# A change to a kernel

A Trainium2 kernel in Tile. Each change is traced through the code before it is run; then its result is given, and at the end why.

## The inputs

From the reference program:

~~~python
D_MODEL = 2048
BATCH = 1
SEQ = 256
DEPTH = 1
N_META = 16
BLOCK_Q = 128
ATT_HEAD_DIM = 64
ATT_V_DIM = 2 * ATT_HEAD_DIM
ATT_WIDTH = D_MODEL // 2
N_ATT_HEADS = ATT_WIDTH // ATT_V_DIM
CONV_WIDTH = D_MODEL // 2
CONV_K = 3
N_BRANCH = 2
QK_WIDTH = N_ATT_HEADS * 2 * ATT_HEAD_DIM
IN_WIDTH = 3 * QK_WIDTH + 3 * CONV_WIDTH
D_FF = ((8 * D_MODEL // 3 + 255) // 256) * 256
RMS_EPS = 1e-6
NEG_INF = -1e30
kernel_name = "hybrid_diffattn_shortconv_macaron"
_drawn_inputs = setup_inputs
def setup_inputs(seed: int = 0) -> dict:
    key = jax.random.key(seed)
    ks = jax.random.split(key, 24)
    D, F = D_MODEL, D_FF
    def nrm(k, shape, scale):
        return jax.random.normal(k, shape, jnp.float32) * scale
    def gain(k, shape):
        return 1.0 + 0.02 * jax.random.normal(k, shape, jnp.float32)
    return {
        "x": nrm(ks[0], (BATCH, SEQ, D), 1.0),
        "meta_tokens": nrm(ks[1], (N_META, D), 1.0),
        "norm_ffn1": gain(ks[2], (DEPTH, D)),
        "ffn1_w_gu": nrm(ks[3], (DEPTH, D, 2 * F), D ** -0.5),
        "ffn1_w_down": nrm(ks[4], (DEPTH, F, D), F ** -0.5),
        "norm_mix": gain(ks[5], (DEPTH, D)),
        "w_in": nrm(ks[6], (DEPTH, D, IN_WIDTH), D ** -0.5),
        "conv_w": nrm(ks[7], (DEPTH, CONV_K, CONV_WIDTH), CONV_K ** -0.5),
        "lambda_q1": nrm(ks[8], (DEPTH, ATT_HEAD_DIM), 0.1),
        "lambda_k1": nrm(ks[9], (DEPTH, ATT_HEAD_DIM), 0.1),
        "lambda_q2": nrm(ks[10], (DEPTH, ATT_HEAD_DIM), 0.1),
        "lambda_k2": nrm(ks[11], (DEPTH, ATT_HEAD_DIM), 0.1),
        "subln": gain(ks[12], (DEPTH, ATT_V_DIM)),
        "w_branch": nrm(ks[13], (DEPTH, N_BRANCH, ATT_WIDTH, D), ATT_WIDTH ** -0.5),
        "w_gate": nrm(ks[14], (DEPTH, D, N_BRANCH * D), D ** -0.5),
        "w_out": nrm(ks[15], (DEPTH, D, D), D ** -0.5),
        "norm_ffn2": gain(ks[16], (DEPTH, D)),
        "ffn2_w_gu": nrm(ks[17], (DEPTH, D, 2 * F), D ** -0.5),
        "ffn2_w_down": nrm(ks[18], (DEPTH, F, D), F ** -0.5),
        "norm_final": gain(ks[19], (D,)),
    }
def setup_inputs(seed=0):
    import zlib
    import numpy as np
    out = dict(_drawn_inputs(seed))
    spreads = {}
    factors = {'norm_ffn1': 5.104,
     'norm_mix': 2.727,
     'lambda_k1': 8.0,
     'lambda_q2': 8.0,
     'subln': 8.0,
     'norm_ffn2': 8.0,
     'norm_final': 2.911}
    for name, (base, spread) in spreads.items():
        noise = np.random.default_rng([zlib.crc32(name.encode()), seed]).standard_normal(out[name].shape)
        drawn = base * np.exp(spread * noise) if base else spread * noise
        out[name] = __import__('jax').numpy.asarray(drawn.astype(out[name].dtype))
    for name, factor in factors.items():
        out[name] = (out[name] * factor).astype(out[name].dtype)
    return out
~~~

## The kernel

This version passes the check below. Parts that the changes do not touch are left out, as marked.

~~~python
import math
from contextlib import ExitStack
import concourse.bass as bass
import concourse.tile as tile
from concourse import mybir
from concourse._compat import with_exitstack
from concourse.masks import make_identity
F32 = mybir.dt.float32
F32R = mybir.dt.float32r
AF = mybir.ActivationFunctionType
ALU = mybir.AluOpType
AX = mybir.AxisListType
P = 128
D = 2048
SEQ = 256
NMETA = 16
T = SEQ + NMETA
F = 5632
DC = D // P
GC = 4
GW = GC * P
W2 = D // 2
NH = 8
HD = 64
EPS = 1e-6
NEG = -1e30
LAM_INIT = 0.8 - 0.6 * math.exp(-0.3 * 0)
KB = 2
W_BUFS = 3
SCRATCH = 4096
N_EV = 8
ST_BUFS = 4
LB = 2
N_ACT = 26
EVICT_AT = 1
WARM = 6
HOLD = 3
LATER_AT = (4, 5)
MIXED = "DDDSDSDS"
SHORT = "DDDSDS"
@with_exitstack
def decoder_layer(ctx: ExitStack, tc: tile.TileContext, t, out):
    nc = tc.nc
    const = ctx.enter_context(tc.tile_pool(name="const", bufs=1))
    wpool = ctx.enter_context(tc.tile_pool(name="w", bufs=W_BUFS))
    apool = ctx.enter_context(tc.tile_pool(name="a", bufs=N_ACT))
    tmp = ctx.enter_context(tc.tile_pool(name="tmp", bufs=2))
    psum = ctx.enter_context(tc.tile_pool(name="ps", bufs=8, space=bass.MemoryType.PSUM))
    def bank(name):
        return psum.tile([P, 512], F32, tag="acc", name=name)
    def wide(shape, name):
        return tmp.tile(shape, F32, tag="wide", bufs=3, name=name)
    def ev(shape, name):
        return tmp.tile(shape, F32, tag="ev", bufs=N_EV, name=name)
    ident = const.tile([P, P], F32, name="ident")
    make_identity(nc, ident)
    warm = bank("warm")
    for _ in range(WARM):
        nc.tensor.matmul(warm[:, :P], ident, ident, start=True, stop=True)
    grow = const.tile([DC, P], F32, name="grow")
    nc.scalar.dma_start(out=grow, in_=t["norm_ffn1"][0].rearrange("(c p) -> c p", p=P))
    x = t["x"][0]
    xm = [apool.tile([NMETA, W2], F32, tag="act", name=f"xm{q}") for q in range(2)]
    xin = [[apool.tile([P, W2], F32, tag="act", name=f"xin{q}{i}") for i in range(2)] for q in range(2)]
    def load_x(k):
        q, cs = k // 2, slice(k % 2 * GW, (k % 2 + 1) * GW)
        for i in range(2):
            nc.sync.dma_start(out=xin[q][i][:, cs], in_=x[i * P : (i + 1) * P, k * GW : (k + 1) * GW])
    load_x(0)
    for q in range(2):
        nc.scalar.dma_start(out=xm[q], in_=t["meta_tokens"][:, q * W2 : (q + 1) * W2])
    NV = 2 * DC + 3 * NH + 1
    vrows = const.tile([NV, P], F32, name="vrows")
    G_MIX, G_FFN2, G_CONV, G_SUB = 0, DC, 2 * DC, NV - 1
    def load_gain(g0, src):
        nc.gpsimd.dma_start(out=vrows[g0 : g0 + DC, :], in_=src.rearrange("(c p) -> c p", p=P))
    load_gain(G_MIX, t["norm_mix"][0])
    load_gain(G_FFN2, t["norm_ffn2"][0])
# ... lines 79 to 82 left out
    lamv = const.tile([P, 4, HD], F32, name="lamv")
    for i, n in enumerate(("lambda_q1", "lambda_k1", "lambda_q2", "lambda_k2")):
        nc.gpsimd.dma_start(out=lamv[:, i, :], in_=t[n][0:1, :].to_broadcast([P, HD]))
    ones = const.tile([P, P], F32, name="ones")
    nc.vector.memset(ones, 1.0)
    mask = const.tile([P, T], F32, name="mask")
# ... lines 89 to 100 left out
    gain1 = const.tile([P, DC], F32, name="gain1")
    nc.vector.tensor_copy(gain1, gp[:, :DC])
    vec = const.tile([P, NV], F32, name="vec")
    def col(i):
        return vec[:, i : i + 1]
    lam = const.tile([P, 1], F32, name="lam")
    subg = const.tile([P, 1], F32, name="subg")
    def make_vec():
        vp = bank("vp")
        nc.tensor.transpose(vp[:, :NV], vrows, ident[:NV, :NV])
        nc.vector.tensor_copy(vec, vp[:, :NV])
    def make_lam():
        lprod = tmp.tile([P, 2, HD], F32, tag="lprod", bufs=1, name="lprod")
        nc.vector.tensor_mul(lprod, lamv[:, 0:4:2, :], lamv[:, 1:4:2, :])
        ldot = const.tile([P, 2], F32, name="ldot")
        nc.vector.tensor_reduce(out=ldot, in_=lprod, axis=AX.X, op=ALU.add)
        lexp = const.tile([P, 2], F32, name="lexp")
        nc.scalar.activation(lexp, ldot, AF.Exp)
        nc.vector.tensor_sub(lam, lexp[:, 0:1], lexp[:, 1:2])
        nc.vector.tensor_scalar_add(lam, lam, LAM_INIT)
        nc.vector.tensor_scalar_mul(subg, col(G_SUB), 1.0 - LAM_INIT)
    sF = [apool.tile([P, GC, T], F32, tag="act", name=f"s{g}") for g in range(DC // GC)]
    def s(c, t0, t1=T):
        return sF[c // GC][:, c % GC, t0:t1]
    class Act:
        def __init__(self, name, chunks, width):
            self.width = width
            self.tiles = [
                apool.tile([P, 2, 2, width], F32R, tag="act", name=f"{name}{g}") for g in range(chunks // 2)
            ]
        def both(self, c, t0, t1):
            return self.tiles[c // 2][:, c % 2, :, t0:t1]
        def part(self, c, lo, t0, t1):
            return self.tiles[c // 2][:, c % 2, lo, t0:t1]
    def split(act, g, src):
        for k in range(2):
            tl, f = act.tiles[2 * g + k], src[:, 2 * k : 2 * k + 2, :]
            nc.scalar.copy(out=tl[:, :, 0, :], in_=f)
            nc.vector.tensor_sub(tl[:, :, 1, :], f, tl[:, :, 0, :].bitcast(F32))
    def gain_split(h, c, gain):
        w = h.width
        hi, lo = h.part(c, 0, 0, w), h.part(c, 1, 0, w)
        a = nc.scalar.mul(hi, s(c, T - w), gain)
        b = nc.vector.scalar_tensor_tensor(
            out=lo, in0=s(c, T - w), scalar=gain, in1=hi.bitcast(F32), op0=ALU.mult, op1=ALU.subtract
        )
        return a.ins, b.ins
    class Norm:
        def __init__(self, n0, name):
            self.n0, self.name, self.ssq = n0, name, None
        def add(self, c):
            first = self.ssq is None
            if first:
                self.ssq = tmp.tile([P, T], F32, tag="ssq", name="ssq")
            sq = self.ssq if first else tmp.tile([P, T], F32, tag="sq", name="sq")
            nc.scalar.activation(sq[:, self.n0 :], s(c, self.n0), AF.Square)
            if not first:
                self.last = nc.vector.tensor_add(self.ssq[:, self.n0 :], self.ssq[:, self.n0 :], sq[:, self.n0 :])
        def end(self):
            n0 = self.n0
            ps = bank("ssq_ps")
            nc.tensor.matmul(ps[:, n0:T], ones, self.ssq[:, n0:], start=True, stop=True)
            ms = tmp.tile([P, T], F32, tag="ms", bufs=1, name="ms")
            nc.vector.tensor_scalar(ms[:, n0:], ps[:, n0:T], 1.0 / D, EPS, op0=ALU.mult, op1=ALU.add)
            self.rstd = tmp.tile([P, T], F32, tag="rstd", name="rstd")
            rsqrt(self.rstd[:, n0:], ms[:, n0:], [P, T - n0], self.name)
        def end_tok(self):
            ms = const.tile([P, 2], F32, name="tms" + self.name)
            for i in range(2):
                ps = bank("ssq_ps")
                nc.tensor.matmul(
                    ps[:, :1], self.ssq[:, NMETA + i * P : NMETA + (i + 1) * P], ones[:, 0:1], start=True, stop=True
                )
                nc.vector.tensor_scalar(ms[:, i : i + 1], ps[:, :1], 1.0 / D, EPS, op0=ALU.mult, op1=ALU.add)
            self.rtok = const.tile([P, 2], F32, name="rtok" + self.name)
            rsqrt(self.rtok, ms, [P, 2], "t" + self.name)
    def rsqrt(out_, ms, shape, name):
        a = tmp.tile([P, T], F32, tag="rsa", bufs=1, name="rsa" + name)[:, : shape[1]]
        nc.scalar.activation(a, ms, AF.Sqrt)
        nc.vector.reciprocal(out_, a)
        nc.vector.tensor_mul(a, out_, out_)
        nc.vector.tensor_mul(a, a, ms)
        nc.vector.tensor_scalar(a, a, -0.5, 1.5, op0=ALU.mult, op1=ALU.add)
        nc.vector.tensor_mul(out_, out_, a)
    pending = []
    side = []
    def linear(act, chunks, w, k0, c0, t0, t1, name, evict, before=None, side_at=(5, 9, 13)):
        n = t1 - t0
        kb = KB
        nl = kb if before is not None else LB * kb
        acc = [bank(f"{name}_{j}") for j in range(GC)]
        for b in range(0, len(chunks), kb):
            blk = chunks[b : b + kb]
            r0 = (k0 + blk[0]) * P
            wh = wpool.tile([P, kb, GW], F32R, tag="wh", name="wh")
            wl = wpool.tile([P, kb, GW], F32R, tag="wl", name="wl")
            m = len(blk)
            if b % nl == 0:
                st = wpool.tile([P, LB * kb, GW], F32, tag="st", bufs=ST_BUFS, name="st")
                ml = min(nl, len(chunks) - b)
                nc.sync.dma_start(
                    out=st[:, :ml, :],
                    in_=w[r0 : r0 + ml * P, c0 : c0 + GW].rearrange("(c p) f -> p c f", p=P),
                )
            sw = st[:, b % nl : b % nl + m, :]
            with ExitStack() as order:
                if before is not None:
                    for ins in before(blk):
                        order.enter_context(tc.issue_after(ins))
                nc.scalar.copy(out=wh[:, :m, :], in_=sw)
                nc.vector.tensor_sub(wl[:, :m, :], sw, wh[:, :m, :].bitcast(F32))
            for i, c in enumerate(blk):
                first, last = b + i == 0, b + i == len(chunks) - 1
                for j in range(GC):
                    a, f = acc[j][:, :n], slice(j * P, (j + 1) * P)
                    if 2 * n <= 512:
                        nc.tensor.matmul(acc[j][:, : 2 * n], wh[:, i, f], act.both(c, t0, t1), start=first, stop=False)
                    else:
                        nc.tensor.matmul(a, wh[:, i, f], act.part(c, 0, t0, t1), start=first, stop=False)
                        nc.tensor.matmul(a, wh[:, i, f], act.part(c, 1, t0, t1), start=False, stop=False)
                    nc.tensor.matmul(a, wl[:, i, f], act.part(c, 0, t0, t1), start=False, stop=last)
                if b + i == EVICT_AT:
                    flush()
                if b + i in side_at and side:
                    side.pop(0)()
        flush()
        pending.append(lambda: evict(acc))
    def total(ps, n):
        if 2 * n > 512:
            return ps[:, :n]
        b = ev([P, SEQ], "half")
        nc.scalar.copy(out=b[:, :n], in_=ps[:, n : 2 * n])
        nc.vector.tensor_add(b[:, :n], ps[:, :n], b[:, :n])
        return b[:, :n]
    def flush():
        while pending:
            pending.pop(0)()
    ng = F // GW
    halves = [list(range(0, (ng + 1) // 2)), list(range((ng + 1) // 2, ng))]
    def gate_up(h, half, w_gu, norm, n0, before=None):
        n = T - n0
        m = Act("m", len(half) * GC, n)
        for gi, g in enumerate(half):
            sg = wide([P, GC, T], "sg")
            def gate(pg, sg=sg):
                rstd = norm.rstd[:, n0:]
                for j in range(GC):
                    gs = ev([P, 2, T], "gs")
                    gt, sgm = gs[:, 0, :], gs[:, 1, :]
                    nc.vector.tensor_mul(gt[:, :n], total(pg[j], n), rstd)
                    nc.scalar.activation(sgm[:, :n], gt[:, :n], AF.Sigmoid)
                    nc.vector.tensor_mul(gt[:, :n], gt[:, :n], rstd)
                    nc.vector.tensor_mul(sg[:, j, :n], gt[:, :n], sgm[:, :n])
            def up(pu, sg=sg, gi=gi):
                for j in range(GC):
                    nc.vector.tensor_mul(sg[:, j, :n], total(pu[j], n), sg[:, j, :n])
                split(m, gi, sg[:, :, :n])
            linear(h, list(range(DC)), w_gu, 0, g * GW, 0, n, "pg", gate, before=before)
            before = None
            linear(h, list(range(DC)), w_gu, 0, F + g * GW, 0, n, "pu", up)
        return m
    class Chain:
        def __init__(self, engine):
            self.engine, self.last = engine, None
        def __getattr__(self, name):
            f = getattr(self.engine, name)
            def run(*a, **k):
                r = f(*a, **k)
                if self.last is not None:
                    tc.add_manual_dep(
                        r.ins,
                        self.last.name,
                        mybir.DependencyInfo(mybir.DependencyClass.NoSync, mybir.DependencyReason.DATA),
                        reason="chain",
                    )
                self.last = r.ins
                return r
            return run
    dve = Chain(nc.vector)
    todo = []
    class Pairs:
        def __init__(self, name, kinds):
            self.kinds, self.tiles, self.f = kinds, [], {}
            for g, kind in enumerate(kinds):
                if kind == "D":
                    self.tiles.append(apool.tile([P, 2, 2, SEQ], F32R, tag="act", name=f"{name}{g}"))
                else:
                    a = apool.tile([P, 2, 4, P], F32R, tag="act", name=f"{name}a{g}")
                    b = apool.tile([P, 2, 4, P], F32R, tag="act", name=f"{name}b{g}")
                    self.tiles.append((a, b))
        def part(self, c, lo, i):
            g, k = c // 2, c % 2
            if self.kinds[g] == "S":
                return self.block(g, (1, 0, 2, 3)[2 * k + i], lo)
            return self.tiles[g][:, k, lo, i * P : (i + 1) * P]
        def block(self, g, n, lo):
            a, b = self.tiles[g]
            return a[:, lo, n, :] if n < 4 else b[:, lo, n - 4, :]
        def combine(self, g, xf, v):
            a, b = self.tiles[g]
            def lo(tl, f):
                nc.scalar.copy(out=tl[:, 0], in_=f)
                v.tensor_sub(tl[:, 1], f, tl[:, 0].bitcast(F32))
            def first():
                v.tensor_sub(xf[:, 4:6, :], xf[:, 0:1, :].to_broadcast([P, 2, P]), xf[:, 1:4:2, :])
                v.tensor_sub(xf[:, 6, :], xf[:, 1, :], xf[:, 5, :])
                v.tensor_sub(xf[:, 7, :], xf[:, 2, :], xf[:, 6, :])
            return [lambda: lo(a, xf[:, 0:4, :]), first, lambda: lo(b, xf[:, 4:8, :])]
        def gained(self, c, gain):
# ... lines 310 to 322 left out
            if k:
                for step in self.combine(g, self.f.pop(g), nc.vector):
                    step()
        def turned(self, g, mt, k):
            pt = bank("mt_ps")
            mixed = self.kinds[g] == "S"
            for c in range(2):
                for i in range(2):
                    at = (1, 0, 2, 3)[2 * c + i] if mixed else 2 * c + i
                    nc.tensor.transpose(
                        pt[:, at * P : (at + 1) * P], mt[:, i, (2 * k + c) * P : (2 * k + c + 1) * P], ident
                    )
            if mixed:
                xf = wide([P, 8, P], "xf")
                nc.scalar.copy(out=xf[:, 0:4, :].rearrange("p a b -> p (a b)"), in_=pt)
                todo.extend(self.combine(g, xf, dve))
                return
            tl, f = self.tiles[g], pt.rearrange("p (c t) -> p c t", c=2)
            nc.scalar.copy(out=tl[:, :, 0, :], in_=f)
            todo.insert(0, lambda: dve.tensor_sub(tl[:, :, 1, :], f, tl[:, :, 0, :].bitcast(F32)))
    class Slot:
        def __init__(self, prep, products, room, after=()):
            self.prep, self.products, self.room, self.after = prep, products, room, list(after)
    def new_w():
        wh = wpool.tile([P, 2, GW], F32R, tag="wh", name="wh")
        wl = wpool.tile([P, 2, GW], F32R, tag="wl", name="wl")
        return wh, wl
    def cast(wt, sw):
        nc.scalar.copy(out=wt[0][:, : sw.shape[1], :], in_=sw)
    def rest(wt, sw):
        m = sw.shape[1]
        dve.tensor_sub(wt[1][:, :m, :], sw, wt[0][:, :m, :].bitcast(F32))
    class Mixed:
        def __init__(self, act, pairs, w, k0, c0, c1, name, evict, steps=(), hold=0):
            self.act, self.w, self.k0, self.c0, self.c1, self.name = act, w, k0, c0, c1, name
            self.kinds = ["D" if hold else act.kinds[g] for g in pairs]
            self.banks, self.count = {}, {}
            for kind in self.kinds:
                for n in ("C11", "C12", "C21") + (("D22",) if kind == "D" else ("P1", "P5", "P6", "P7")):
                    self.count[n] = self.count.get(n, 0) + (6 if kind == "D" else 3)
            self.whole = dict(self.count)
            self.slots = []
            for n, g in enumerate(pairs):
                if self.kinds[n] == "D":
                    self.direct(g, hold if n >= len(pairs) - (hold + 1) // 2 else 0, n == len(pairs) - 1)
                else:
                    self.mixed(g)
            for at, f in steps:
                self.slots[at].after.append(f)
            if hold:
                self.late(evict)
                return
            sl = self.slots
            sl[-3].after.append(lambda: evict.copies(self.banks))
            sl[-2].after.append(lambda: evict.soon(self.banks))
            sl[-1].after.append(lambda: evict.late(self.banks))
        def load(self, g):
            st = wpool.tile([P, 4, GW], F32, tag="st", bufs=ST_BUFS, name="st")
            st4 = st.rearrange("p (c q) f -> p c q f", c=2)
            r0 = (self.k0 + 2 * g) * P
            rows = self.w[r0 : r0 + 2 * P, :].rearrange("(c p) f -> p c f", p=P)
            c0, c1 = self.c0, self.c1
            if c1 == c0 + GW:
                nc.sync.dma_start(out=st4.rearrange("p c q f -> p c (q f)"), in_=rows[:, :, c0 : c0 + 2 * GW])
            else:
                for q, cq in enumerate((c0, c1)):
                    nc.sync.dma_start(out=st4[:, :, q, :], in_=rows[:, :, cq : cq + GW])
            return st
        def product(self, n, lhs, wh, wl):
            if n not in self.banks:
                self.banks[n] = bank(self.name + n)
            ps, count = self.banks[n], self.count
            for x, wt in ((lhs(0), wh), (lhs(1), wh), (lhs(0), wl)):
                nc.tensor.matmul(ps, x, wt, start=count[n] == self.whole[n], stop=count[n] == 1)
                count[n] -= 1
        def direct(self, g, hold, last):
            v = {}
            self.held = getattr(self, "held", [])
            def prep(k):
                if k == 0:
                    v["st"] = self.load(g)
                sw = v["st"][:, 2 * k : 2 * k + 2, :]
                v[k] = new_w()
                cast(v[k], sw)
                rest(v[k], sw)
            def half(k, i, q):
                wh, wl = v[k]
                self.product(
                    ("C11", "C12", "C21", "D22")[2 * i + q],
                    lambda lo: self.act.part(2 * g + k, lo, i),
                    wh[:, q, :], wl[:, q, :],
                )
            def products(k):
                kept = hold and (2 if last else hold - 2) >= 2 - k
                for i in range(2):
                    if i and kept:
                        self.held.append(lambda q: half(k, 1, q))
                        continue
                    for q in range(2):
                        half(k, i, q)
            for k in range(2):
                self.slots.append(Slot(lambda k=k: prep(k), lambda k=k: products(k), 2))
        def mixed(self, g):
            v = {}
            def part(x, n, wt, q):
                self.product(n, lambda lo: self.act.block(g, x, lo), wt[0][:, q, :], wt[1][:, q, :])
            def raw():
                st = v["st"] = self.load(g)
                v["r"], v["a"] = new_w(), new_w()
                ta = v["ta"] = wpool.tile([P, 2, GW], F32, tag="sum", bufs=2, name="ta")
                cast(v["r"], st[:, 0:4:2, :])
                dve.tensor_add(ta, st[:, 0:4:3, :], st[:, 1:2, :].to_broadcast([P, 2, GW]))
                cast(v["a"], ta)
                rest(v["r"], st[:, 0:4:2, :])
            def sums():
                st, ta = v["st"], v["ta"]
                v["b"] = new_w()
                tb = v["tb"] = wpool.tile([P, 2, GW], F32, tag="sum", bufs=2, name="tb")
                dve.tensor_add(tb[:, 0, :], ta[:, 0, :], st[:, 3, :])
                dve.tensor_add(tb[:, 1, :], tb[:, 0, :], st[:, 2, :])
                cast(v["b"], tb)
                rest(v["a"], ta)
            def sums2():
                rest(v["b"], v["tb"])
            def single():
                v["s"] = new_w()
                sw = v["st"][:, 3:4, :]
                cast(v["s"], sw)
                rest(v["s"], sw)
            def p(*xs):
                for x, n, key, q in xs:
                    part(x, n, v[key], q)
# ... lines 455 to 459 left out
            ]
        def late(self, evict):
            def first():
                for q in range(2):
                    evict(0, q, self.banks["C11" if q == 0 else "C12"])
            def second(q):
                for f in self.held:
                    f(q)
                evict(1, q, self.banks["C21" if q == 0 else "D22"])
            self.slots[-1].after += [first, lambda: second(0), lambda: second(1)]
    def stream(linears, ahead=2):
        slots = [x for l in linears for x in l.slots]
        for n in range(ahead):
            slots[n].prep()
        for n, slot in enumerate(slots):
            if n + ahead < len(slots):
                slots[n + ahead].prep()
            slot.products()
            if n == EVICT_AT:
                flush()
            for f in slot.after:
# ... lines 481 to 487 left out
        def copies(self, B):
            self.q1, self.q5 = ev([P, GW], "q1"), ev([P, GW], "q5")
            nc.scalar.copy(out=self.q1, in_=B["P1"])
            nc.scalar.copy(out=self.q5, in_=B["P5"])
    class Gated(Evict):
        def __init__(self, gi, norm, mt):
            self.gi, self.norm, self.mt = gi, norm, mt
        def soon(self, B):
            self.q5d, self.w = ev([P, GW], "q5d"), ev([P, GW], "w")
            dve.tensor_add(self.q5d, B["D22"], self.q5)
            dve.tensor_sub(self.w, B["P6"], self.q1)
        def late(self, B):
            q1, q5, q5d, w = self.q1, self.q5, self.q5d, self.w
            r = [self.norm.rtok[:, i : i + 1] for i in range(2)]
            mt = self.mt["mt"] = wide([P, 2, GW], "mt")
            w2, g0, g1, u0 = [ev([P, GW], n) for n in ("w2", "g0", "g1", "u0")]
            dve.tensor_add(w2, B["P7"], w)
            def gate(g, op, c, x, r):
                op(g, B[c], x)
                nc.scalar.activation(g, g, AF.Silu, scale=r)
            def out_(i, u, g):
                dve.scalar_tensor_tensor(out=mt[:, i, :], in0=u, scalar=r[i], in1=g, op0=ALU.mult, op1=ALU.mult)
            todo.extend([
                lambda: gate(g0, dve.tensor_add, "C11", q1, r[0]),
                lambda: gate(g1, dve.tensor_sub, "C21", w2, r[1]),
                lambda: dve.tensor_add(w, w, q5),
                lambda: dve.tensor_add(u0, B["C12"], w),
                lambda: out_(0, u0, g0),
                lambda: dve.tensor_add(q5d, w2, q5d),
                lambda: out_(1, q5d, g1),
            ])
    class Added(Evict):
        def __init__(self, v, after):
            self.v, self.after = v, after
        def plus(self, i, q, x, f=0.5):
            v = self.v[i][q]
            dve.scalar_tensor_tensor(out=v, in0=x, scalar=f, in1=v, op0=ALU.mult, op1=ALU.add)
        def soon(self, B):
            self.w = ev([P, GW], "w")
            self.plus(1, 1, B["D22"])
            dve.tensor_sub(self.w, B["P6"], self.q1)
        def late(self, B):
            q1, q5, w = self.q1, self.q5, self.w
            w2 = ev([P, GW], "w2")
            dve.tensor_add(w2, B["P7"], w)
            todo.extend([
                lambda: self.plus(0, 0, B["C11"]),
                lambda: self.plus(1, 0, B["C21"]),
                lambda: self.plus(0, 1, B["C12"]),
                lambda: dve.tensor_add(w, w, q5),
                lambda: self.plus(1, 0, w2, -0.5),
                lambda: self.plus(0, 1, w),
                lambda: dve.tensor_add(w2, w2, q5),
                lambda: self.plus(1, 1, w2),
                lambda: self.plus(0, 0, q1),
            ])
            for i in range(2):
                for q in range(2):
                    todo.append(lambda i=i, q=q: self.after(i, q))
    h1 = Act("h1", DC, T)
    norm1 = Norm(0, "1")
    def prep(c):
        pt = bank("pt")
        q, cs = c // NH, slice(c % NH * P, (c % NH + 1) * P)
        nc.tensor.transpose(pt[:, :NMETA], xm[q][:, cs], ident[:NMETA, :NMETA])
        for i in range(2):
            nc.tensor.transpose(pt[:, NMETA + i * P : NMETA + (i + 1) * P], xin[q][i][:, cs], ident)
        v = nc.vector.tensor_copy(s(c, 0), pt[:, :T])
        a, b = gain_split(h1, c, gain1[:, c : c + 1])
        return a, v.ins
    def before1(blk):
        c = blk[0]
        if c // 2 + 1 < 4:
            load_x(c // 2 + 1)
        r = []
        for k in blk:
            a, v = prep(k)
            r = [a, v]
        if c:
            for k in blk:
                norm1.add(k - 2)
        if c == DC - 2:
            for k in blk:
                norm1.add(k)
            pending.append(norm1.end)
            side.append(make_vec)
            def lam_step():
                with tc.issue_after(norm1.last.ins):
                    make_lam()
            side.append(lam_step)
        return r
    h2 = Act("h2", DC, T)
    norm2 = Norm(0, "2")
    def after1(c):
        gain_split(h2, c, col(G_MIX + c))
        norm2.add(c)
        if c == DC - 1:
            side.append(norm2.end)
    for half in halves:
        m = gate_up(h1, half, t["ffn1_w_gu"][0], norm1, 0, before1 if half is halves[0] else None)
        for c in range(0, DC, GC):
            def down(pd, c=c, final=half is halves[-1]):
                for j in range(GC):
                    nc.vector.scalar_tensor_tensor(
                        out=s(c + j, 0), in0=pd[j][:, :T], scalar=0.5, in1=s(c + j, 0), op0=ALU.mult, op1=ALU.add
                    )
                    if final:
                        after1(c + j)
            linear(m, list(range(len(half) * GC)), t["ffn1_w_down"][0], half[0] * GC, c * P, 0, T, "pd", down)
    w_in, w_gate, w_out = t["w_in"][0], t["w_gate"][0], t["w_out"][0]
    w_br = t["w_branch"][0]
    allk = list(range(DC))
    qT, kT = [None, None], [None, None]
    vA = apool.tile([NMETA, NH, P], F32, tag="act", name="vA")
    vN = [apool.tile([P, 2, GC, P], F32, tag="act", name=f"vN{g}") for g in range(2)]
    oN = [apool.tile([P, 2, GC, P], F32, tag="act", name=f"oN{g}") for g in range(2)]
    osq = const.tile([P, 2, NH], F32, name="osq")
    def qk_evict(dst, g, n0, nm):
        def f(ps):
            tl = apool.tile([P, GC, T - n0], F32, tag="act", name=f"{nm}T{g}")
            for j in range(GC):
                nc.vector.tensor_mul(tl[:, j, :], total(ps[j], T - n0), norm2.rstd[:, n0:])
            dst[g] = tl
        return f
    def v_evict(g):
        def f(ps):
# ... lines 614 to 617 left out
            def meta():
                pa = bank("pa")
                for j in range(GC):
                    nc.tensor.transpose(pa[:NMETA, j * P : (j + 1) * P], vt[:, j, :NMETA], ident)
                nc.vector.tensor_copy(vA[:, g * GC : (g + 1) * GC, :].rearrange("p c v -> p (c v)"), pa[:NMETA, :])
            def real(i):
                pv = bank("pv")
                for j in range(GC):
                    nc.tensor.transpose(pv[:, j * P : (j + 1) * P], vt[:, j, NMETA + i * P : NMETA + (i + 1) * P], ident)
                nc.scalar.copy(out=vN[g][:, i, :, :].rearrange("p c v -> p (c v)"), in_=pv)
            def all_():
                meta()
                real(0)
                real(1)
            side.insert(0, all_)
        return f
    class Unit:
        def __init__(self, h, qt):
            self.h, self.qt, self.g, self.j = h, qt, h // GC, h % GC
        def scores(self):
# ... lines 638 to 649 left out
            mx = tmp.tile([P, 2], F32, tag="mx", name="mx")
            nc.vector.tensor_reduce(out=mx, in_=sc[:, :, :nk], axis=AX.X, op=ALU.max, negate=True)
            sm = tmp.tile([P, 2], F32, tag="sm", name="sm")
# ... lines 653 to 656 left out
            rs = tmp.tile([P, 2], F32, tag="rs", name="rs")
# ... lines 658 to 664 left out
        def turn(self):
            qt, sc = self.qt, self.sc
            pa = bank("aT")
            nc.tensor.transpose(pa[:NMETA, 2 * P : 3 * P], sc[:, 0, :NMETA], ident)
            for i in range(qt + 1):
                nc.tensor.transpose(pa[:, i * P : (i + 1) * P], sc[:, 0, NMETA + i * P : NMETA + (i + 1) * P], ident)
            ab = ev([P, 3, P], "ab")
            self.aA, self.aB = ab[:NMETA, 2, :], ab[:, :2, :]
            nc.scalar.copy(out=self.aA, in_=pa[:NMETA, 2 * P : 3 * P])
            nc.scalar.copy(
                out=self.aB[:, : qt + 1, :].rearrange("p i k -> p (i k)"), in_=pa[:, : (qt + 1) * P]
            )
        def values(self):
            h, qt, g, j = self.h, self.qt, self.g, self.j
            po = bank("po")
            nc.tensor.matmul(po[:, :P], self.aA, vA[:, h, :], start=True, stop=False)
            for i in range(qt + 1):
                nc.tensor.matmul(po[:, :P], self.aB[:, i, :], vN[g][:, i, j, :], start=False, stop=i == qt)
            nc.vector.tensor_copy(oN[g][:, qt, j, :], po[:, :P])
            junk = tmp.tile([P, P], F32, tag="junk", bufs=1, name="junk")
            nc.scalar.activation(junk, oN[g][:, qt, j, :], AF.Square, accum_out=osq[:, qt, h : h + 1])
    ya = Act("ya", NH, SEQ)
    ors = const.tile([P, 2 * NH], F32, name="ors")
    def att_norm():
        oms = const.tile([P, 2 * NH], F32, name="oms")
        nc.vector.tensor_scalar(
            oms, osq.rearrange("p a b -> p (a b)"), 1.0 / P, EPS, op0=ALU.mult, op1=ALU.add
        )
        rsqrt(ors, oms, [P, 2 * NH], "o")
    yf = [None, None]
    def att_out(h):
        def f():
            g, j = h // GC, h % GC
            if j == 0:
                yf[g] = wide([P, GC, SEQ], "yf")
            pt = bank("yt")
            for qt in range(2):
                o = oN[g][:, qt, j, :]
                nc.vector.tensor_scalar_mul(o, o, ors[:, qt * NH + h : qt * NH + h + 1])
                nc.tensor.transpose(pt[:, qt * P : (qt + 1) * P], o, ident)
            nc.vector.tensor_scalar_mul(yf[g][:, j, :], pt[:, :SEQ], subg)
            if j == GC - 1:
                split(ya, g, yf[g])
# ... lines 708 to 714 left out
            def att_step(i):
                def f():
                    if 0 <= i - 2 < len(units):
                        units[i - 2].values()
                    if 0 <= i - 1 < len(units):
                        units[i - 1].turn()
                    if i < len(units):
                        units[i].scores()
                return f
# ... lines 724 to 729 left out
    for g in range(2):
        cg = wide([P, GC, T], "cg")
        yv = apool.tile([P, GC, SEQ], F32, tag="act", name=f"yv{g}")
        def c_evict(ps, cg=cg):
            for j in range(GC):
                nc.vector.tensor_mul(cg[:, j, :nu], ps[j][:, :nu], norm2.rstd[:, n0:])
                nc.vector.tensor_mul(cg[:, j, :nu], cg[:, j, :nu], norm2.rstd[:, n0:])
        def u_evict(ps, cg=cg, yv=yv, g=g):
            for j in range(GC):
                nc.vector.tensor_mul(cg[:, j, :nu], ps[j][:, :nu], cg[:, j, :nu])
                taps = [col(G_CONV + k * NH + g * GC + j) for k in range(3)]
                nc.vector.tensor_scalar_mul(yv[:, j, :], cg[:, j, 0:SEQ], taps[0])
                for k in (1, 2):
                    nc.vector.scalar_tensor_tensor(
                        out=yv[:, j, :], in0=cg[:, j, k : k + SEQ], scalar=taps[k], in1=yv[:, j, :],
                        op0=ALU.mult, op1=ALU.add,
                    )
        def b_evict(ps, yv=yv, g=g):
            for j in range(GC):
                nc.vector.tensor_mul(yv[:, j, :], yv[:, j, :], norm2.rstd[:, NMETA:])
                nc.vector.tensor_mul(yv[:, j, :], total(ps[j], SEQ), yv[:, j, :])
            split(yc, g, yv)
        linear(h2, allk, w_in, 0, 4 * W2 + g * GW, n0, T, "c", c_evict)
        linear(h2, allk, w_in, 0, 5 * W2 + g * GW, n0, T, "u", u_evict)
        linear(h2, allk, w_in, 0, 3 * W2 + g * GW, NMETA, T, "b", b_evict)
    mg = Act("mg", DC, SEQ)
    for d in range(D // GW):
        mf = wide([P, GC, T], "mf")
        for br, y in ((1, yc), (0, ya)):
            gt = wide([P, GC, SEQ], "gate")
            def g_evict(ps, gt=gt):
                for j in range(GC):
                    nc.vector.tensor_mul(gt[:, j, :], total(ps[j], SEQ), norm2.rstd[:, NMETA:])
                nc.scalar.activation(gt, gt, AF.Sigmoid)
            def z_evict(ps, br=br, gt=gt, mf=mf, d=d):
                for j in range(GC):
                    if br == 1:
                        nc.vector.tensor_mul(mf[:, j, :SEQ], total(ps[j], SEQ), gt[:, j, :])
                    else:
                        nc.vector.tensor_mul(gt[:, j, :], total(ps[j], SEQ), gt[:, j, :])
                        nc.vector.tensor_add(mf[:, j, :SEQ], mf[:, j, :SEQ], gt[:, j, :])
                if br == 0:
                    split(mg, d, mf[:, :, :SEQ])
            linear(h2, allk, w_gate, 0, br * D + d * GW, NMETA, T, "g", g_evict)
            while side and br == 0 and d == 0:
                side.pop(0)()
            linear(y, list(range(NH)), w_br[br], 0, d * GW, 0, SEQ, "z", z_evict)
    h3 = Pairs("h3", MIXED)
    norm3 = Norm(NMETA, "3")
    sT = [[apool.tile([P, W2], F32, tag="act", name=f"sT{i}{q}") for q in range(2)] for i in range(2)]
    def turn(d, i):
        pt = bank("st_ps")
        for j in range(GC):
            nc.tensor.transpose(pt[:, j * P : (j + 1) * P], s(d * GC + j, NMETA + i * P, NMETA + (i + 1) * P), ident)
        nc.scalar.copy(out=sT[i][d // 2][:, d % 2 * GW : (d % 2 + 1) * GW], in_=pt)
    for d in range(D // GW):
        def o_evict(ps, d=d):
            for j in range(GC):
                c = d * GC + j
                for k in range(2):
                    nc.vector.tensor_add(s(c, NMETA), ps[j][:, k * SEQ : (k + 1) * SEQ], s(c, NMETA))
                h3.gained(c, col(G_FFN2 + c))
                norm3.add(c)
            if d == D // GW - 1:
                side.insert(0, norm3.end_tok)
            side.extend(lambda d=d, i=i: turn(d, i) for i in range(2))
        linear(mg, allk, w_out, 0, d * GW, 0, SEQ, "o", o_evict)
    gfin = [apool.tile([P, W2], F32, tag="act", name=f"gfin{q}") for q in range(2)]
    fss = const.tile([P, 2, 2 * 2], F32, name="fss")
    def finish(i):
        ssq = const.tile([P, 1], F32, name=f"fssq{i}")
        nc.vector.tensor_reduce(out=ssq, in_=fss[:, i, :], axis=AX.X, op=ALU.add)
        fms = const.tile([P, 1], F32, name=f"fms{i}")
        nc.vector.tensor_scalar(fms, ssq, 1.0 / D, EPS, op0=ALU.mult, op1=ALU.add)
        fr = const.tile([P, 1], F32, name=f"fr{i}")
        rsqrt(fr, fms, [P, 1], f"f{i}")
        for q in range(2):
            y = sT[i][q]
            if q:
                nc.scalar.mul(y, y, fr)
            else:
                nc.vector.tensor_scalar_mul(y, y, fr)
            nc.sync.dma_start(out=out[i * P : (i + 1) * P, q * W2 : (q + 1) * W2], in_=y)
    w_gu, w_down = t["ffn2_w_gu"][0], t["ffn2_w_down"][0]
    thirds = [list(range(0, 4)), list(range(4, 8)), list(range(8, ng))]
    linears, turns = [], []
    def side_step():
        if side:
            side.pop(0)()
    def load_gfin():
        for q in range(2):
            nc.gpsimd.dma_start(
                out=gfin[q],
                in_=t["norm_final"][q * W2 : (q + 1) * W2].rearrange("(o d) -> o d", o=1).to_broadcast([P, W2]),
            )
    for third in thirds:
        kinds = MIXED if len(third) == GC else SHORT
        m = Pairs("m", kinds)
        for gi, g in enumerate(third):
            mt = {}
            steps = list(zip(LATER_AT, turns))
            if not linears:
                steps += [(at, side_step) for at in range(2, 14)]
            linears.append(
                Mixed(h3, range(DC // 2), w_gu, 0, g * GW, F + g * GW, "pg", Gated(gi, norm3, mt), steps)
            )
            turns = [lambda m=m, gi=gi, mt=mt, k=k: m.turned(2 * gi + k, mt["mt"], k) for k in range(2)]
        final = third is thirds[-1]
        for u in range(2):
            def after(i, q, u=u, final=final):
                if not final:
                    return
                v = sT[i][u][:, q * GW : (q + 1) * GW]
                k = u * 2 + q
                sq = wide([P, GW], "fsq")
                nc.scalar.activation(sq, v, AF.Square, accum_out=fss[:, i, k : k + 1])
                dve.tensor_mul(v, v, gfin[u][:, q * GW : (q + 1) * GW])
                if k == 3:
                    finish(i)
            def down(i, q, ps, u=u, after=after):
                v = sT[i][u][:, q * GW : (q + 1) * GW]
                dve.scalar_tensor_tensor(out=v, in0=ps, scalar=0.5, in1=v, op0=ALU.mult, op1=ALU.add)
                after(i, q)
            last = final and u == 1
            v = [[sT[i][u][:, q * GW : (q + 1) * GW] for q in range(2)] for i in range(2)]
            steps = list(zip(LATER_AT, turns))
            if final and u == 0:
                steps.append((0, load_gfin))
            linears.append(
                Mixed(
                    m, range(len(kinds)), w_down, third[0] * GC, u * W2, u * W2 + GW, "pd",
                    down if last else Added(v, after), steps, HOLD if last else 0,
                )
            )
            turns = []
    stream(linears)
_INS = [
# ... lines 867 to 870 left out
def kernel(**inputs):
    import numpy as _np
    import concourse.bacc as _bacc
    from concourse.bass_utils import run_bass_kernel_spmd as _run
    nc = _bacc.Bacc("TRN2", target_bir_lowering=False, num_devices=1, dynamic_dma_scratch_size=SCRATCH)
    arrays, args = {}, {}
    for name in _INS:
        a = _np.ascontiguousarray(inputs[name])
        arrays[f"in_{name}_dram"] = a
        args[name] = nc.dram_tensor(f"in_{name}_dram", a.shape, mybir.dt.from_np(a.dtype), kind="ExternalInput").ap()
    out = nc.dram_tensor("out_dram", (1, SEQ, D), F32, kind="ExternalOutput").ap()
    with tile.TileContext(nc) as tc:
        decoder_layer(tc, args, out[0])
    r = _run(nc, [arrays], core_ids=[0])
    return r.results[0]["out_dram"]
~~~

## The check

Each version is built for the chip and then run in the instruction-level simulator with its race detector on. The run must end, and the outputs must be finite and agree with the reference within bounds. A version can fail by a data race, a semaphore race, a deadlock, NaN or inf, wrong values, a read of memory that it has not written, or a refusal by the build. The simulator fills memory that was never written with NaN and refuses most reads of bytes that still belong to an earlier tile. Tile gives a tile its slot at its first write; tiles of one tag take their slots in the order in which the code first writes them, while other ready work may be reordered; a deadlock over slots is found when the kernel is built. The race detector takes semaphore waits and drains, with what follows from them, as order. Queue order serves between TensorE's matmuls and transposes, except in the row-tile case below; on another engine it does not order a compute instruction's write after an earlier compute instruction's read, whatever the distance. It also counts as data races, when nothing orders them, two engines on one PSUM bank and 32-partition quadrant, reads included; two matmuls from different row tiles of one tiling mode into one bank and quadrant; and two Pool instructions in which different Q7 cores both read or both write the same 16 partitions, the cores being counted from each operand's start partition. A wait on an engine's compute instruction covers its earlier compute instructions. Most reads of SBUF or PSUM bytes last written under another tensor's name are refused, padding included.

## Change 1, to the kernel above

~~~diff
--- before.py
+++ after.py
@@ -34,6 +34,7 @@
 N_ACT = 26
 EVICT_AT = 1
 WARM = 6
+SPARE = 3
 HOLD = 3
 LATER_AT = (4, 5)
 MIXED = "DDDSDSDS"
@@ -184,7 +185,7 @@
         nc.vector.tensor_mul(out_, out_, a)
     pending = []
     side = []
-    def linear(act, chunks, w, k0, c0, t0, t1, name, evict, before=None, side_at=(5, 9, 13)):
+    def linear(act, chunks, w, k0, c0, t0, t1, name, evict, before=None, side_at=(5, 9, 13), evict_at=EVICT_AT):
         n = t1 - t0
         kb = KB
         nl = kb if before is not None else LB * kb
@@ -203,12 +204,12 @@
                     in_=w[r0 : r0 + ml * P, c0 : c0 + GW].rearrange("(c p) f -> p c f", p=P),
                 )
             sw = st[:, b % nl : b % nl + m, :]
-            with ExitStack() as order:
-                if before is not None:
-                    for ins in before(blk):
-                        order.enter_context(tc.issue_after(ins))
-                nc.scalar.copy(out=wh[:, :m, :], in_=sw)
-                nc.vector.tensor_sub(wl[:, :m, :], sw, wh[:, :m, :].bitcast(F32))
+            if before is not None:
+                before.first(blk)
+            a = nc.scalar.copy(out=wh[:, :m, :], in_=sw)
+            v = nc.vector.tensor_sub(wl[:, :m, :], sw, wh[:, :m, :].bitcast(F32))
+            if before is not None:
+                before.ahead(blk, a.ins, v.ins)
             for i, c in enumerate(blk):
                 first, last = b + i == 0, b + i == len(chunks) - 1
                 for j in range(GC):
@@ -219,7 +220,7 @@
                         nc.tensor.matmul(a, wh[:, i, f], act.part(c, 0, t0, t1), start=first, stop=False)
                         nc.tensor.matmul(a, wh[:, i, f], act.part(c, 1, t0, t1), start=False, stop=False)
                     nc.tensor.matmul(a, wl[:, i, f], act.part(c, 0, t0, t1), start=False, stop=last)
-                if b + i == EVICT_AT:
+                if b + i == evict_at:
                     flush()
                 if b + i in side_at and side:
                     side.pop(0)()
@@ -431,9 +432,9 @@
                 v["r"], v["a"] = new_w(), new_w()
                 ta = v["ta"] = wpool.tile([P, 2, GW], F32, tag="sum", bufs=2, name="ta")
                 cast(v["r"], st[:, 0:4:2, :])
+                rest(v["r"], st[:, 0:4:2, :])
                 dve.tensor_add(ta, st[:, 0:4:3, :], st[:, 1:2, :].to_broadcast([P, 2, GW]))
                 cast(v["a"], ta)
-                rest(v["r"], st[:, 0:4:2, :])
             def sums():
                 st, ta = v["st"], v["ta"]
                 v["b"] = new_w()
@@ -546,36 +547,53 @@
                     todo.append(lambda i=i, q=q: self.after(i, q))
     h1 = Act("h1", DC, T)
     norm1 = Norm(0, "1")
-    def prep(c):
-        pt = bank("pt")
-        q, cs = c // NH, slice(c % NH * P, (c % NH + 1) * P)
-        nc.tensor.transpose(pt[:, :NMETA], xm[q][:, cs], ident[:NMETA, :NMETA])
-        for i in range(2):
-            nc.tensor.transpose(pt[:, NMETA + i * P : NMETA + (i + 1) * P], xin[q][i][:, cs], ident)
-        v = nc.vector.tensor_copy(s(c, 0), pt[:, :T])
-        a, b = gain_split(h1, c, gain1[:, c : c + 1])
-        return a, v.ins
-    def before1(blk):
-        c = blk[0]
-        if c // 2 + 1 < 4:
-            load_x(c // 2 + 1)
-        r = []
-        for k in blk:
-            a, v = prep(k)
-            r = [a, v]
-        if c:
-            for k in blk:
-                norm1.add(k - 2)
-        if c == DC - 2:
-            for k in blk:
-                norm1.add(k)
-            pending.append(norm1.end)
+    class First:
+        def __init__(self):
+            self.v = {}
+        def turned(self, c):
+            pt = bank("pt")
+            q, cs = c // NH, slice(c % NH * P, (c % NH + 1) * P)
+            nc.tensor.transpose(pt[:, :NMETA], xm[q][:, cs], ident[:NMETA, :NMETA])
+            for i in range(2):
+                nc.tensor.transpose(pt[:, NMETA + i * P : NMETA + (i + 1) * P], xin[q][i][:, cs], ident)
+            nc.vector.tensor_copy(s(c, 0), pt[:, :T])
+        def first(self, blk):
+            c = blk[0]
+            if c // 2 + 1 < 4:
+                load_x(c // 2 + 1)
+            if c:
+                return
+            self.turned(0)
+            gain_split(h1, 0, gain1[:, 0:1])
+            self.turned(1)
+            spare = bank("spare")
+            for _ in range(SPARE):
+                nc.tensor.matmul(spare[:, :P], ident, ident, start=True, stop=True)
+        def ahead(self, blk, a, v):
+            c = blk[0]
+            with tc.issue_after(a), tc.issue_after(v):
+                if c == 0:
+                    gain_split(h1, 1, gain1[:, 1:2])
+                for k in (c + 2, c + 3):
+                    if k < DC:
+                        self.turned(k)
+                        gain_split(h1, k, gain1[:, k : k + 1])
+                if c >= 4:
+                    for k in blk:
+                        norm1.add(k - 4)
+            if c < DC - 2:
+                return
+            def end():
+                for k in range(DC - 4, DC):
+                    norm1.add(k)
+                norm1.end()
+            pending.append(end)
             side.append(make_vec)
             def lam_step():
                 with tc.issue_after(norm1.last.ins):
                     make_lam()
             side.append(lam_step)
-        return r
+    before1 = First()
     h2 = Act("h2", DC, T)
     norm2 = Norm(0, "2")
     def after1(c):
@@ -796,23 +814,33 @@
         linear(mg, allk, w_out, 0, d * GW, 0, SEQ, "o", o_evict)
     gfin = [apool.tile([P, W2], F32, tag="act", name=f"gfin{q}") for q in range(2)]
     fss = const.tile([P, 2, 2 * 2], F32, name="fss")
-    def finish(i):
+    pre = const.tile([P, 2], F32, name="pre")
+    froot = const.tile([P, 1], F32, name="froot")
+    def begin(i):
         ssq = const.tile([P, 1], F32, name=f"fssq{i}")
-        nc.vector.tensor_reduce(out=ssq, in_=fss[:, i, :], axis=AX.X, op=ALU.add)
-        fms = const.tile([P, 1], F32, name=f"fms{i}")
-        nc.vector.tensor_scalar(fms, ssq, 1.0 / D, EPS, op0=ALU.mult, op1=ALU.add)
-        fr = const.tile([P, 1], F32, name=f"fr{i}")
-        rsqrt(fr, fms, [P, 1], f"f{i}")
-        for q in range(2):
-            y = sT[i][q]
-            if q:
+        dve.tensor_reduce(out=ssq, in_=fss[:, i, :3], axis=AX.X, op=ALU.add)
+        dve.tensor_scalar(pre[:, i : i + 1], ssq, 1.0 / D, EPS, op0=ALU.mult, op1=ALU.add)
+    def finish(i, parts):
+        fms, fr, a = [const.tile([P, 1], F32, name=f"{n}{i}") for n in ("fms", "fr", "fa")]
+        dve.tensor_scalar(fms, fss[:, i, 3:4], 1.0 / D, pre[:, i : i + 1], op0=ALU.mult, op1=ALU.add)
+        nc.scalar.activation(a, fms, AF.Sqrt)
+        dve.reciprocal(fr, a)
+        dve.scalar_tensor_tensor(out=a, in0=fr, scalar=fr, in1=fms, op0=ALU.mult, op1=ALU.mult)
+        dve.tensor_scalar(a, a, -0.5, 1.5, op0=ALU.mult, op1=ALU.add)
+        dve.tensor_mul(fr, fr, a)
+        for k in (3, 0, 2, 1):
+            y = parts[k]
+            if k == 3:
                 nc.scalar.mul(y, y, fr)
             else:
-                nc.vector.tensor_scalar_mul(y, y, fr)
-            nc.sync.dma_start(out=out[i * P : (i + 1) * P, q * W2 : (q + 1) * W2], in_=y)
+                dve.tensor_scalar_mul(y, y, fr)
+            (nc.scalar if k == 3 else nc.sync).dma_start(
+                out=out[i * P : (i + 1) * P, k * GW : (k + 1) * GW], in_=y
+            )
     w_gu, w_down = t["ffn2_w_gu"][0], t["ffn2_w_down"][0]
     thirds = [list(range(0, 4)), list(range(4, 8)), list(range(8, ng))]
     linears, turns = [], []
+    parts = [{}, {}]
     def side_step():
         if side:
             side.pop(0)()
@@ -843,9 +871,19 @@
                 k = u * 2 + q
                 sq = wide([P, GW], "fsq")
                 nc.scalar.activation(sq, v, AF.Square, accum_out=fss[:, i, k : k + 1])
-                dve.tensor_mul(v, v, gfin[u][:, q * GW : (q + 1) * GW])
-                if k == 3:
-                    finish(i)
+                if (i, k) == (1, 1):
+                    nc.scalar.activation(froot, fss[:, 1, 1:2], AF.Sqrt)
+                y = ev([P, GW], "y") if u else v
+                step = lambda: dve.tensor_mul(y, v, gfin[u][:, q * GW : (q + 1) * GW])
+                parts[i][k] = y
+                if not u:
+                    todo.append(step)
+                    return
+                step()
+                if k == 2:
+                    begin(i)
+                else:
+                    finish(i, parts[i])
             def down(i, q, ps, u=u, after=after):
                 v = sT[i][u][:, q * GW : (q + 1) * GW]
                 dve.scalar_tensor_tensor(out=v, in0=ps, scalar=0.5, in1=v, op0=ALU.mult, op1=ALU.add)
~~~

### Trace

1. The diff, in order.
   - `SPARE = 3`, and a new parameter `evict_at=EVICT_AT` in `linear`.
   - In `linear`, `before` becomes an object. `first` runs ahead of the `wh`/`wl` writes, and `ahead` runs after them under `issue_after`.
   - In `raw`, `rest(v["r"], ...)` moves ahead of the add into `ta` (tags `wl`, `sum`).
   - `First` replaces `prep`/`before1`. It touches `pt` and `spare` banks (tag `acc`, 8 banks), `sF`, `h1`, and norm1's `ssq`.
   - `finish` is split into `begin` and `finish`, with const tiles `pre`, `froot`, `fa0` and `fa1`, and four 512-column output DMAs per row tile.
   - `after` defers the u=0 gain multiply through `todo`. For u=1 it writes to a new `ev` tile `y`.

2. `evict_at` defaults to 1 and no printed call passes it, so flushing is unchanged. In `linear`, `a` and `v` are consumed by `before.ahead(blk, a.ins, v.ins)` before the loop rebinds `a`.

3. Is each h1 chunk written before the matmul that reads it?
   - Block c=0: `first` does `turned(0)`, `gain_split` 0 and `turned(1)`. `ahead` does `gain_split` 1, then chunks 2 and 3. The matmuls on chunks 0 and 1 follow.
   - Block c=2: `ahead` makes 4 and 5; the matmuls use 2 and 3.
   - Block c=12 makes 14 and 15. At c=14, `k < DC` stops both.
   - All 16 chunks are made once, each traced before its readers, and Tile tracks the dependencies.

4. Is x loaded in time? `load_x(k)` covers chunks 4k to 4k+3. `load_x(0)` is up front; c=0, 2 and 4 load k=1, 2 and 3. Chunks 4 and 5 are turned at c=2, 8 and 9 at c=6, 12 and 13 at c=10. Every load is traced earlier.

5. Sum of squares. c=4 adds 0 and 1; c=8 adds 4 and 5; c=14 adds 10 and 11. `end()` adds 12 to 15 and then calls `norm1.end()`. It is appended to `pending` at c=14, after the flush at index 1, so the closing `flush()` of the first linear runs it. The gate eviction is appended after that and meets a defined `norm.rstd`. `side` is filled at c=14, past index 13, so `make_vec` and `lam_step` run in the second linear at 5 and 9, where `norm1.last` exists. Sixteen adds, correct order.

6. Could the PSUM slots lock? First writes in tag `acc` go: warm, the unprinted `gp`, pt0, pt1, spare, pt2, pt3, four accumulators, pt4, and so on. The accumulators hold four banks and the pts share the other four. A pt is released by its `tensor_copy`, which from block 0's `ahead` on sits behind that block's `wl` subtraction. That subtraction needs its `st` load and the `wl` slot of three blocks earlier, whose matmuls need chunks made under still earlier blocks. Every edge points backwards, so no cycle forms. `spare` has only TensorE writes and no reader, like `warm`, and shares no bank with a live tile.

7. Do the removed `issue_after` edges carry data safety? They were engine-order hints from `prep` to the weight copies. The data (`st`, `wh`, `h1`) remains under Tile's tracking. The new edges put later-traced instructions behind earlier ones on the same engine.

8. `raw`: `wl` first writes remain r then a, and `wh` remains r then a. `rest(r)` needs `cast(r)` and a `wl` slot. The chained `ta` add now sits behind it. With two slots prepared ahead, those two hold two `wl` tiles and r takes the third, freed by products already traced. `cast(a)` may need a `wh` from slot n, whose matmuls depend on weights prepared earlier, not on `ta`. The list tying mixed steps to slots is left out, but this swap only brings r's residual earlier. Arithmetic is unchanged.

9. Final statistics. In the last linear, `first` runs (0,0) then (0,1), giving k=2 → `begin(0)` and k=3 → `finish(0)`. `second(0)` and `second(1)` give `begin(1)` and `finish(1)`. `begin` reads `fss[:, i, :3]`: columns 0 and 1 come from u=0's `after`, column 2 from the Square just issued. `pre` = sum/D + EPS, and `fms` = `fss[3]`/D + `pre`. This equals the old mean plus EPS. The Newton step forms fr·fr·fms, then 1.5 − 0.5a, then fr·a: the old formula. A [P,1] pointer as second scalar beside an immediate, and `fr` as a pointer scalar, are fp32 operands in SBUF from partition 0.

10. Could deferred u=0 multiplies come after `finish`? `Added.late` queues 9 operations plus 4 calls of `after`, and each call appends one `step`: 17 entries. The final linear is six direct groups, so 12 slots with room 2. The body of `stream` that drains `todo` is left out; if room means entries per slot, the 22 of the first eleven slots cover 17 before the last slot's after-list. The lambdas capture per-call `y`, `v`, `q` and `u`, so late binding does no harm. `gfin` is loaded at slot 0 of the u=0 linear. `parts[i][0]` and `parts[i][1]` are set when `after` runs, ahead of the `step` entries.

11. Output pieces. k=0 and 1 are in-place slices of `sT[i][0]`; k=2 and 3 are `ev` tiles. The order (3, 0, 2, 1) scales each once and writes columns k·512 to (k+1)·512, covering 2048. Square on ScalarE reads `v`, while the multiply writes `y` or, for u=0, `v` itself; Tile tracks that write-after-read. `froot` reads `fss[:, 1, 1:2]` just after its accumulator write and has no reader.

12. `ev` slots: y takes 2048 B within the 2176 B slot size. Four y tiles plus q1, q5, w and w2 make 8 even if all were live, matching `N_EV`.

13. Space, in bytes per partition. act 26·4352 = 113152. w: wh and wl 24576, st 32768, sum 8192, together 65536. tmp: wide 13056, ev 17408, ssq/sq/rstd 6528, ms/rsa 2176, lprod/junk 1024, small 192, together 40384. const, small tiles taken at 32 B: about 5088 before, and four new tiles add 128. With the 4096 scratch the total is 228384 against 229376. Unprinted lines may hold tiles, so the exact total is open, but growth is 128 B against about 992 B. `fms`, `fr` and `fa` come from a list comprehension with no explicit tag; their distinct names should give distinct slots, though the naming rule for that form is not shown by these lines.

14. Weighing. No printed line gives an unwritten read, an unordered pair or a wrong index. The riskiest new access is `finish` scaling `parts[i][0]` and `parts[i][1]` after a deferred gain multiply; 17 queue entries against 12 slots of room 2 close it, subject to the omitted drain. Next are the small space growth and the untagged const tiles. The forecast is that the version passes.

Verdict before the run: it passes the check (chance of passing: 85 in 100).

### Result

The version passed the check.

## Why change 1 passed

A near version deadlocked:

~~~text
DeadlockException: Deadlock detected!
Tile ssq_ps_684 (needed by I-685, InstMatmult from kernel.py::163) is waiting for a slot of tag 'acc' of pool 'ps' (bufs=8); all of that tag's slots are held by pg_0_151, pg_1_152, pg_2_153, pg_3_154, pu_0_540, pu_1_541, pu_2_542, pu_3_543.
Tile wh_945 (needed by I-947, InstTensorCopy from kernel.py::209) is waiting for a slot of tag 'wh' (without tag= or offset=, a tile's tag is its name) of pool 'w' (bufs=3); all of that tag's slots are held by wh_849, wh_887, wh_915.
[cut]
~~~

From that version to this one:

~~~diff
--- before.py
+++ after.py
@@ -258,9 +258,6 @@
                 split(m, gi, sg[:, :, :n])
             linear(h, list(range(DC)), w_gu, 0, g * GW, 0, n, "pg", gate, before=before)
-            more = {}
-            if before is not None:
-                more = dict(side_at=(1, 3, 5, 7, 11, 13), evict_at=9)
             before = None
-            linear(h, list(range(DC)), w_gu, 0, F + g * GW, 0, n, "pu", up, **more)
+            linear(h, list(range(DC)), w_gu, 0, F + g * GW, 0, n, "pu", up)
         return m
     class Chain:
@@ -582,15 +579,14 @@
                         self.turned(k)
                         gain_split(h1, k, gain1[:, k : k + 1])
-                if c >= DC // 2:
+                if c >= 4:
                     for k in blk:
-                        norm1.add(k - DC // 2)
+                        norm1.add(k - 4)
             if c < DC - 2:
                 return
-            def add(c):
-                for k in range(c, c + 2):
+            def end():
+                for k in range(DC - 4, DC):
                     norm1.add(k)
-                if c == DC - 2:
-                    norm1.end()
-            side.extend(lambda c=c: add(c) for c in range(DC // 2, DC, 2))
+                norm1.end()
+            pending.append(end)
             side.append(make_vec)
             def lam_step():
~~~

The easiest place to break is where the first gate eviction, the norm and the eight `acc` banks meet. `gate` reads `norm.rstd`, and `rstd` needs `ssq_ps`, which is itself an `acc` bank. The four pg banks stay held until `gate` has read them.

Here `pending.append(end)` runs at c=14 of the first linear. That linear's closing `flush()` writes `ssq_ps` before any pu bank gets its first write, so only the four pg banks are held for long and the pts drain through the rest. `gate` is traced at index 1 of the pu linear. `make_vec` asks for `vp` at index 5, after that eviction.

The near version put the last adds and `norm1.end()` into `side`. With `side_at=(1, 3, 5, 7, 11, 13)`, the fourth entry, which calls `norm1.end()`, came at index 7 of the pu linear, and `evict_at=9` put `gate` later still. By then pu_0 to pu_3 held the other four banks. The message lists exactly pg_0 to pg_3 and pu_0 to pu_3, with `ssq_ps_684` waiting. pg waits for `rstd`, `rstd` for `ssq_ps`, and `ssq_ps` for a bank; pu waits for its reader `up`, which multiplies by the `sg` that `gate` writes. The `wh_945` line is likely a consequence.

The rule of a slot at first write, in code order, comes from the stated check; the holders come from the message.

On a chip. No chip run of this version is shown, and a pass in the simulator leaves that open.

The trace in hindsight. Step 5 decided it: `end` runs in the closing `flush()` of the first linear, before the gate eviction. It used this only to show that `norm.rstd` is defined, however. Step 6 counted banks for the pts and the accumulators but left out `ssq_ps` and `vp`, so the bank cycle that the near version met was not tested, and step 14 named a different risk.

Step 8 relied on the left-out list of mixed steps, and step 10 on the left-out drain in `stream` and a guess about `room`; the pass settles both for the simulator. It also settles the space total of step 13. The message's words "without tag= or offset=, a tile's tag is its name" settle the doubt about the untagged const tiles.

To carry over. When a change moves a norm's end or an eviction between side work and flushes, list the PSUM tiles by first write. Check that any bank the eviction depends on is taken before the next product's accumulators fill the tag.
